# A change to a kernel

A Trainium2 kernel in raw Bass. Each change is traced through the code before it is run; then its result is given, and at the end why.

## The inputs

From the reference program:

~~~python
D_MODEL = 1024
BATCH = 1
SEQ = 128
DEPTH = 1
DEC_BATCH = 1
DEC_SEQ = 512
PAST_LEN = 128
GRID_W = 64
RMS_EPS = 1e-6
DN_HEADS = 8
DN_DK = 128
DN_DV = 128
DN_WK = DN_HEADS * DN_DK
DN_WV = DN_HEADS * DN_DV
DN_CONV = 3
DN_CHUNK = 64
NA_HEADS = 8
NA_HD = 64
NA_W = NA_HEADS * NA_HD
NA_KR = 8
NA_KC = 16
NA_QCB = 16
NA_SLAB = 32
NA_NCB = GRID_W // NA_QCB
FFN_HIDDEN = -(-8 * D_MODEL // (3 * 256)) * 256
OFF_Z = 2 * DN_WK + DN_WV
OFF_BETA = OFF_Z + DN_WV
OFF_A = OFF_BETA + 2 * DN_HEADS
OFF_NA = OFF_A + 2 * DN_HEADS
OFF_GATE = OFF_NA + 3 * NA_W
N_IN = OFF_GATE + 2 * D_MODEL
kernel_name = 'hybrid_deltanet_natten_dit_step'
_drawn_inputs = setup_inputs
def setup_inputs(seed: int = 0) -> dict:
    key = jax.random.key(seed)
    ks = jax.random.split(key, 26)
    f32 = jnp.float32
    D = D_MODEL
    def nrm(k, shape, s):
        return jax.random.normal(k, shape, f32) * s
    dt = jnp.exp(jax.random.uniform(ks[13], (DEPTH, 2, DN_HEADS), f32, math.log(1e-3), math.log(1e-1)))
    return {
        'x_prompt': nrm(ks[0], (BATCH, SEQ, D), 1.0),
        'x_sample': nrm(ks[1], (DEC_BATCH, DEC_SEQ, D), 1.0),
        'c': nrm(ks[2], (DEC_BATCH, D), 1.0),
        'cache_na_k': nrm(ks[3], (DEC_BATCH, DEPTH, PAST_LEN, NA_HEADS, NA_HD), 1.0),
        'cache_na_v': nrm(ks[4], (DEC_BATCH, DEPTH, PAST_LEN, NA_HEADS, NA_HD), 1.0),
        'state_dn': nrm(ks[5], (DEC_BATCH, DEPTH, 2, DN_HEADS, DN_DK, DN_DV), DN_DK ** -0.5),
        'c_ctx': nrm(ks[6], (D,), 1.0),
        'w_ada': nrm(ks[7], (DEPTH, D, 6 * D), 0.5 * D ** -0.5),
        'b_ada': nrm(ks[8], (DEPTH, 6 * D), 0.02),
        'norm1_g': 1.0 + nrm(ks[9], (DEPTH, D), 0.02),
        'w_in': nrm(ks[10], (DEPTH, D, N_IN), D ** -0.5),
        'dn_conv': nrm(ks[11], (DEPTH, DN_CONV, 2 * DN_WK + DN_WV), DN_CONV ** -0.5),
        'dn_a_log': jnp.log(jax.random.uniform(ks[12], (DEPTH, 2, DN_HEADS), f32, 1.0, 16.0)),
        'dn_dt_bias': dt + jnp.log(-jnp.expm1(-dt)),
        'dn_norm_g': 1.0 + nrm(ks[14], (DEPTH, DN_DV), 0.02),
        'w_pa': nrm(ks[15], (DEPTH, DN_WV, D), DN_WV ** -0.5),
        'na_qnorm_g': 1.0 + nrm(ks[16], (DEPTH, NA_HD), 0.02),
        'na_knorm_g': 1.0 + nrm(ks[17], (DEPTH, NA_HD), 0.02),
        'na_rpb': nrm(ks[18], (DEPTH, NA_HEADS, 2 * NA_KR - 1, 2 * NA_KC - 1), 0.1),
        'w_pb': nrm(ks[19], (DEPTH, NA_W, D), NA_W ** -0.5),
        'w_out': nrm(ks[20], (DEPTH, D, D), D ** -0.5),
        'norm2_g': 1.0 + nrm(ks[21], (DEPTH, D), 0.02),
        'ffn_w1': nrm(ks[22], (DEPTH, D, FFN_HIDDEN), D ** -0.5),
        'ffn_w3': nrm(ks[23], (DEPTH, D, FFN_HIDDEN), D ** -0.5),
        'ffn_w2': nrm(ks[24], (DEPTH, FFN_HIDDEN, D), FFN_HIDDEN ** -0.5),
    }
def setup_inputs(seed=0):
    import zlib
    import numpy as np
    out = dict(_drawn_inputs(seed))
    spreads = {}
    factors = {'cache_na_k': 5.32,
     'cache_na_v': 3.913,
     'state_dn': 6.653,
     'dn_norm_g': 26.873,
     'na_qnorm_g': 8.0,
     'na_knorm_g': 8.21,
     'na_rpb': 64.0,
     'norm2_g': 8.0}
    for name, (base, spread) in spreads.items():
        noise = np.random.default_rng([zlib.crc32(name.encode()), seed]).standard_normal(out[name].shape)
        drawn = base * np.exp(spread * noise) if base else spread * noise
        out[name] = jnp.asarray(drawn.astype(out[name].dtype))
    for name, factor in factors.items():
        out[name] = (out[name] * factor).astype(out[name].dtype)
    return out
~~~

## The kernel

This version passes the check below. Parts that the changes do not touch are left out, as marked.

~~~python
from contextlib import ExitStack
import numpy as np
import concourse.bass as bass
from concourse import mybir
F32 = mybir.dt.float32
F32R = mybir.dt.float32r
ACT = mybir.ActivationFunctionType
ALU = mybir.AluOpType
AX = mybir.AxisListType
ds = bass.ds
P = 128
D = 1024
KD = D // P
CTX, LAT = 128, 512
TOK = LAT + CTX
NT = TOK // P
CT = LAT // P
EPS = 1e-6
H, DK = 8, 128
U = 2 * NT
# ... lines 21 to 29 left out
GRID_W, ROWS = 64, 8
KR, KC = 8, 16
RPB = (2 * KR - 1) * (2 * KC - 1)
NEG = -1e30
NG, EG, NEG_EG, EK, GL, BETA = range(6)
NPRM = 6
LEVELS = (16,)
# ... lines 37 to 43 stand in the diff
    squares = np.stack([k <= i, k >= i, k > i, k < i, k == i, k + i >= 0, k // 16 == i // 16, k // 64 == i // 64], 1).astype(np.float32)
    row, col = np.arange(P)[:, None] % 32, np.arange(32)[None]
# ... lines 46 to 55 left out
    for cb in range(GRID_W // KC):
        q = cb * KC + np.arange(P)[:, None] % KC
        key = (cb - 1) * KC + np.arange(3 * KC)[None]
        first = np.clip(q - KC // 2, 0, GRID_W - KC)
        window[:, cb] = np.where((key >= first) & (key < first + KC), 0.0, NEG)
    return squares.reshape(P, -1), levels.reshape(P, -1), window.reshape(P, -1)
class Steps:
    def __init__(self, sem, names):
        self.sem, self.names, self.at = sem, names, {n: i + 1 for i, n in enumerate(names)}
        assert len(self.at) == len(names), names
        self.n, self.next, self.owed = len(names), 0, 0
    def done(self, ins, name):
        assert self.names[self.next % self.n] == name, (self.names[self.next % self.n], name)
        ins.then_inc(self.sem, 1 + self.owed)
        self.next, self.owed = self.next + 1, 0
    def pass_to(self, name):
        while self.names[self.next % self.n] != name:
            self.next, self.owed = self.next + 1, self.owed + 1
    def leave_out(self, name):
        assert self.names[self.next % self.n] == name
        self.next, self.owed = self.next + 1, self.owed + 1
    def settle(self, e):
        if self.next > self.owed:
            e.wait_ge(self.sem, self.next - self.owed)
        e.sem_inc(self.sem, self.owed)
        self.owed = 0
    def value(self, turn, name):
        return (turn + 1) * self.n + self.at[name]
    def after(self, name):
        return self.at[name]
def wait_apart(e, passed, *waits):
    values = [value if isinstance(value, int) else e.to_reg(value) for _, value in waits]
    e.wait_ge(passed, 1)
# ... lines 89 to 95 stand in the diff
    for s in range(NT):
        if s:
# ... lines 98 to 112 stand in the diff
EXT = list(range(2 * NE)) + [n for i in range(H - 3) for n in (NA_N + 2 * i, NA_N + 2 * i + 1, 2 * NE + i)]
EXT += list(range(NA_N + 2 * (H - 3), NE * (H - 1) + NE_LAST)) + [NA_N - 1]
assert sorted(EXT) == list(range(NE * (H - 1) + NE_LAST))
STRIPS = {"first": (0, "k", 1, "v", "z", 2), "mid": ("q", 0, "k", 1, "v", "z", 2), "last": (0, 1, 2, 3, 4, 5, "z", 6)}
# ... lines 117 to 120 left out
def strip_split(part, at):
# ... lines 122 to 128 stand in the diff
    names += ["X64", "XT diag", "Y5", "XT64", "lo 5", "P6", "lo z", "Y6", "taps"]
    for s in range(NT):
# ... lines 131 to 133 left out
        names += ["lo 6"] if s == NT - 1 else []
# ... lines 135 to 141 stand in the diff
PAIRS_OF_HEADS = G // 2
def key_tiles(c):
    if c == CT:
        return [], 3 * P, (3 * P, 4 * P)
    first, last = max(c - 1, 0), min(c + 1, CT - 1)
    at = P if last - first == 1 else 0
# ... lines 148 to 199 left out
POOL_STEPS = ["A", "dt"]
OPERANDS = ("A11", "S1", "S2", "A12", "S3", "S4", "A22")
# ... lines 202 to 206 left out
LAST = len(TURNS) - 1
UPS = [n for n, (kind, _) in enumerate(TURNS) if kind == "up"]
def round_of(n):
    kind, what = TURNS[n]
# ... lines 211 to 228 left out
        kind, what = TURNS[n]
# ... lines 230 to 243 left out
    late = ["B11 2", "D1 2"]
    for n in range(FIRST, LAST + 1):
        kind, what = TURNS[n]
# ... lines 247 to 270 left out
    soon, late = [], ["B11 2", "D1 2"]
    for n in range(FIRST, LAST + 1):
        more = [f"{o} {n + 1}" for o in OPERANDS] if n < LAST else []
# ... lines 274 to 295 left out
        for done, o in second if TURNS[n][1][1] == 1 else usual:
# ... lines 297 to 305 left out
def build(nc, A):
    top = ExitStack()
    with top:
        def sb(name, shape, stack=top, dtype=F32):
            return stack.enter_context(nc.sbuf_tensor(name, shape, dtype))
        def sem(name):
            return top.enter_context(nc.semaphore(name))
        def sb_rounded(name, shape, stack=top):
            with ExitStack() as same_place:
                plain = sb(name, shape, same_place)
            return plain, sb(name + "_r", shape, stack, F32R)
        sq_c = sb("sq_c", [P, NSQ, P])
# ... lines 318 to 329 left out
        ps = top.enter_context(nc.psum_tensor("ps", [P, 8, 512], F32))
        mid = top.enter_context(ExitStack())
# ... lines 332 to 336 left out
        IDN = sq_c[:, ID, :]
# ... lines 338 to 340 left out
        ROW16 = lv_c[:, 2 * len(LEVELS) + 1, 2:18]
# ... lines 342 to 395 left out
        raw = {k: sem(f"raw_{k}") for k in "qkv"}
        ld_e = sem("ld_e")
        strip_e = sem("strip_e")
        e_out = sem("e_out")
# ... lines 400 to 406 left out
        pe_dn = Steps(sem("pe_dn"), pe_steps())
        act_dn = Steps(sem("act_dn"), act_steps())
        dve_dn = Steps(sem("dve_dn"), dve_steps())
        pool_dn = Steps(sem("pool_dn"), POOL_STEPS)
# ... lines 411 to 477 left out
        WH = [WAH_r[:, (2 + i) * D:(3 + i) * D].rearrange("p (k c) -> p k c", k=KD) for i in range(2)]
# ... lines 479 to 484 left out
        rows = sb("rows", [P, 2, P], start)
# ... lines 486 to 495 left out
        squares = sqx[:, :, :].rearrange("p j c -> p (j c)")[:, 0:D]
        arow0 = squares.rearrange("p (j c) -> p j c", j=2)
        diag = rstd[:, :].rearrange("p (t c) -> p t c", t=NT)
# ... lines 499 to 506 left out
        dn = work.enter_context(ExitStack())
# ... lines 508 to 514 stand in the diff
        dt = sb("dt", [P, U, P], dn)
        Sc = sb("Sc", [P, 2, P], dn)
        rv = sb("rv", [P, 4, P], dn)
        rr, vn = rv[:, 0:2, :], rv[:, 2:4, :]
        tq = sb("tq", [P, 2, P], dn)
        ob = sb("ob", [P, 2, NT, P], dn)
# ... lines 521 to 527 stand in the diff
        bk = sb("bk", [P, 2, U], dn)
        dtm = dt
# ... lines 530 to 538 stand in the diff
        osum, osq, osc = ob[:, 0, :, :], ob[:, 0, :, :], ob[:, 1, :, :]
        oss = sb("oss", [P, NT], dn)
# ... lines 541 to 544 left out
        conv = sb("conv", [P, 3, TOK + 4], dn)
        msk = sb("msk", [P, 2, P], dn)
# ... lines 547 to 552 stand in the diff
        by_pair = WAf.rearrange("p (b c) -> p b c", b=2)
        qn = by_pair[:, :, 0:TOK]
# ... lines 555 to 580 left out
        LASTW, LASTW_r = ([w[:, 0, :, :], we, w[:, 1, :, :], w[:, 2, :, :], we, w[:, 2, :, :], we] for w, we in ((W, WE), (W_r, WE_r)))
        def raw_of(part, kind):
# ... lines 583 to 590 stand in the diff
            if isinstance(kind, str):
# ... lines 592 to 604 left out
        late = top.enter_context(ExitStack())
# ... lines 606 to 620 left out
        HT = TOK // 2
# ... lines 622 to 642 left out
        exact = t_big[:, :, :, :].rearrange("p t k c -> p (t k c)").rearrange("p (k c) -> p k c", k=KD)
        def blocks_of(flat, at, n=KD // 2):
# ... lines 645 to 705 left out
        def cells_at(g):
            return ROW_GROUP * ROW_GROUP * g * (g + 1) // 2
        def typed(t, lo=0, n=NT):
# ... lines 709 to 784 left out
            def head(h, strips_after_next):
                if strips_after_next:
                    strip_in("q", h + 2)
                else:
                    e.wait_ge(strip["q"], h + 2)
                    e.dma_start(LASTW[0], w_in[:, :, ds(OFF_NA + EXT[(h + 1) * NE] * P, P)]).then_inc(ld_w["q"], 16)
                extra_in(h, 1)
                extra_store(h, 0)
                ada_second(h)
                if strips_after_next:
                    strip_in("k", h + 2)
                extra_in(h, 2)
                extra_store(h, 1)
                rows_out(h)
                if strips_after_next:
                    strip_in("v", h + 2)
                states_out(h)
                opening(h + 1, strips_after_next)
                if strips_after_next:
                    extra_in(h + 1, 0)
                else:
                    e.wait_ge(strip_e, (h + 1) * NE + 1)
                    e.dma_start(LASTW[1], w_in[:, :, ds(OFF_NA + EXT[(h + 1) * NE + 1] * P, P)]).then_inc(ld_e, 16)
                extra_store(h, 2)
# ... lines 809 to 875 left out
            e.wait_ge(pe_dn.sem, pe_dn.value(last, "Y6"))
            e.wait_ge(dve_dn.sem, dve_dn.value(last, "Y6"))
# ... lines 878 to 892 left out
            e.wait_ge(pool_dn.sem, pool_dn.value(last, "A"))
# ... lines 894 to 964 left out
            def wait(steps, name):
                e.wait_ge(steps.sem, steps.after(name))
# ... lines 967 to 1014 left out
        def _(e):
# ... lines 1016 to 1058 left out
            def dense(big, small, k, bank=0):
                for i, (w, x) in enumerate(((big, h_big), (big, h_small), (small, h_big))):
                    for b, (a, n) in enumerate(HALVES):
                        m = e.matmul(ps[:, bank + b, 0:n], w[:, k, :], x[:, k, a:a + n], start=k == 0 and i == 0, stop=k == KD - 1 and i == 2, skip_group_check=True)
                return m
# ... lines 1064 to 1113 left out
            for d, t in ((0, CT), (1, CT), *((d, t) for d in range(2) for t in range(CT))):
                dst = ps[:, (5, 7)[d], t * P:(t + 1) * P] if t < CT else ps[:, 6, (2 + d) * P:(3 + d) * P]
# ... lines 1116 to 1118 left out
            e.wait_ge(raw["v"], 1)
            for d in range(2):
                for t in range(NT):
                    dst = ps[32 * d:32 * d + H, t // CT, (t % CT) * P:(t % CT + 1) * P]
# ... lines 1123 to 1132 left out
            e.wait_ge(raw["k"], 1)
            e.wait_ge(pro_lo, 5)
            for k in range(KD):
# ... lines 1136 to 1138 left out
                if k == 1:
                    e.wait_ge(dt_first, 1)
                    e.wait_ge(act_dn.sem, act_dn.value(-1, "square"))
# ... lines 1142 to 1150 stand in the diff
                fill = [(kind, k) for kind in STRIPS[part][:-2] for k in range(KD)]
                zfill = [("z", k) for k in range(KD)]
                order = STRIPS[part]
                def strip_mm(kind, k, bank=None):
                    if bank is None:
                        bank = 2 if kind == order[2] else 0
                    if k == 0 and part == "first" and kind == 0:
                        e.wait_ge(pro_lo, 6)
                    elif k == 0 and kind == STRIPS[part][0]:
# ... lines 1160 to 1166 stand in the diff
                    if kind == "z" and more:
                        e.wait_ge(raw["v"], h + 2)
# ... lines 1169 to 1177 stand in the diff
                        wait(dve_dn, "v ctx")
                    else:
                        i = order.index(kind)
                        of = order[i - 2] if i == 3 else order[i - 1]
                        if isinstance(of, str):
                            e.wait_ge(raw[of], h + 2)
                        else:
                            e.wait_ge(e_out, h * NE + (of + 2))
                def filler(queue, n):
                    for _ in range(min(n, len(queue))):
                        kind, k = queue.pop(0)
                        if k == 0:
                            sums_free(kind)
                        strip_mm(kind, k)
# ... lines 1192 to 1195 left out
                    "last": (12, 2, 2, 2, 2, 2, 2, 2, 3, 3, 4, 4)}[part]))
# ... lines 1197 to 1213 stand in the diff
                        src = kq[:, t, 0, :] if w == 0 else conv[:, 2, at:at + P]
# ... lines 1215 to 1228 stand in the diff
                        g, r = 32 * (u % 4), u // 4 * P
# ... lines 1230 to 1235 left out
                for n in (4, 5):
                    filler(fill, before[f"P{n}"])
                    wait(dve_dn, f"X{n - 1}")
                    wait(act_dn, "L diag" if n < 5 else "L pairs")
                    wide(f"P{n}", Xc, LNTd if n < 5 else LNTp)
                    if n == 4:
                        wait(act_dn, "kd")
                        pe_dn.done(ada_rows(4, 2 * P, WA, ld_wa[0:1], h * 16 + 16), "ada half")
                    filler(fill, before[f"turn P{n}"])
                    wait(act_dn, f"P{n}" if n < 5 else "P5 wide")
# ... lines 1246 to 1250 left out
                    else:
                        wait(act_dn, "P5")
# ... lines 1253 to 1260 left out
                wait_apart(e, vec_out, (act_dn.sem, act_dn.value(h, "Y5")), (dve_dn.sem, dve_dn.value(h, "Y5")))
                for u in (t + d * NT for t in range(NT) for d in range(2)):
                    lo, hi, d = (0, 64, 0) if u < NT else (64, 0, 1)
# ... lines 1264 to 1267 left out
                wait_apart(e, vec_out, (act_dn.sem, act_dn.value(h, "P6")), (dve_dn.sem, dve_dn.value(h, "P6")))
                for u in (t + d * NT for t in range(NT) for d in range(2)):
                    lo, hi, d = (0, 64, 0) if u < NT else (64, 0, 1)
# ... lines 1271 to 1278 left out
                for s in range(NT):
# ... lines 1280 to 1295 left out
                    for d in range(2):
# ... lines 1297 to 1302 left out
                        if s < NT - 1:
                            e.matmul(ps[:, (5, 7)[d], P:2 * P], kd[:, u, :], vn[:, d, :], start=True, stop=True, skip_group_check=True)
# ... lines 1305 to 1310 stand in the diff
                        wait(act_dn, f"v {NT - 1} b")
                        norm_rows()
                    if not more and k == KD // 2:
                        e.wait_ge(rows_kept, H * 4 * 16)
                        wait(dve_dn, f"o {NT - 1} b")
                        for s in range(4):
# ... lines 1317 to 1322 stand in the diff
                    e.wait_ge(act_na.sem, act_na.after("sq 0"))
# ... lines 1324 to 1327 left out
                        pe_na.done(m, f"sums {'qk'[j]} 0")
# ... lines 1329 to 1343 stand in the diff
            def three(bank, big, small, x_big, x_small, k, k_n):
# ... lines 1345 to 1370 left out
            def scores(j):
# ... lines 1372 to 1378 left out
                own = ckT[:, p % 2, :] if c < CT else kn[:, p % 2, LAT:TOK]
# ... lines 1380 to 1633 left out
        def _(e):
# ... lines 1635 to 1705 left out
            def silu(kind, turn):
                j = "qkv".index(kind)
                lat, ctx = conv[:, j, 1:1 + LAT], conv[:, j, 2 + LAT:2 + TOK]
# ... lines 1709 to 1714 left out
            def square(turn):
                e.wait_ge(act_dn.sem, act_dn.value(turn, "silu k"))
                act_dn.done(e.activation(sqkq[:, :, :, :], kq[:, :, :, :], ACT.Square), "square")
            def norm(turn):
                if turn < 0:
                    e.wait_ge(pe_dn.sem, pe_dn.value(turn, "norm"))
                    of_k, of_q = ps[:, 6, 0:NT], ps[:, 6, NT:2 * NT]
                else:
                    e.wait_ge(dve_dn.sem, dve_dn.value(turn, "squares"))
# ... lines 1724 to 1726 left out
            def decay(turn):
# ... lines 1728 to 1752 left out
            def extra_out(j, h, bank=0):
                e.wait_ge(strip_e, h * NE + (j + 2))
                e.wait_ge(st_e, h * (16 * NE) + 16 * (j + 1))
                if EXT[h * NE + j] >= NA_N:
                    for b, (a, n) in enumerate(HALVES):
                        m = e.activation(stage[:, a:a + n], ps[:, bank + b, 0:n], ACT.Tanh, scale=0.5)
                    m.then_inc(e_out, 1)
# ... lines 1760 to 1764 left out
                e.activation(stage[:, LAT:TOK], ps[:, bank + 1, LAT - HT:HT], ACT.Copy).then_inc(e_out, 1)
            act_dn.pass_to("silu v")
            silu("v", -1)
# ... lines 1768 to 1779 stand in the diff
                def big(at):
                    kind = strip_split(part, at)
                    if kind is None and at != "7":
                        act_dn.leave_out(f"hi {at}")
# ... lines 1784 to 1800 stand in the diff
                act_dn.done(m, "L32")
# ... lines 1802 to 1807 stand in the diff
                    extra_out(0, h)
# ... lines 1809 to 1813 left out
                wait(dve_dn, "v ctx")
# ... lines 1815 to 1821 left out
                def wide_out(name, done):
                    wait(pe_dn, f"{name} wide")
                    act_dn.done(e.activation(across, ps[:, 5, 0:3 * P].rearrange("p (r c) -> p r c", r=3), ACT.Copy), done)
                def strip_out(n):
                    kind = STRIPS[part][1 + n]
                    bank = 2 if n == 1 else 0
# ... lines 1828 to 1842 left out
                wait(pe_dn, "P5")
# ... lines 1844 to 1846 left out
                wait(pe_dn, "Y5")
                act_dn.done(e.activation(Yc[:, :, :], ps[:, 6, 0:U * 32].rearrange("p (u c) -> p u c", u=U), ACT.Copy), "Y5")
                wait(pe_dn, "ada rows")
                act_dn.done(e.activation(arow[:, 2 * P:4 * P], ps[:, 4, 0:2 * P], ACT.Copy), "ada rows")
                big("5")
                wait(pe_dn, "P6")
# ... lines 1853 to 1860 left out
                wait(pe_dn, "Y6")
                act_dn.done(e.activation(XT[0:64, 0:NT, 64:128], ps[0:64, 2, 0:NT * 64].rearrange("p (u c) -> p u c", u=NT), ACT.Copy), "Y6")
                for s in range(NT):
# ... lines 1864 to 1869 stand in the diff
                            wait(pe_dn, f"ks {s} {'fb'[d]}")
# ... lines 1871 to 1891 left out
                if more:
# ... lines 1893 to 1895 left out
                    wait(pool_dn, "A")
# ... lines 1897 to 1904 left out
                if not more:
                    e.wait_ge(ld_f0, 48)
                    wait(pool_dn, "A")
# ... lines 1908 to 1915 left out
                wait(dve_dn, "o scaled")
# ... lines 1917 to 1919 left out
                wait(act_dn, "o square")
# ... lines 1921 to 1927 stand in the diff
                    wait(pe_dn, "turn k v")
# ... lines 1929 to 1934 left out
                    act_na.done(e.activation(ss0, ss0, ACT.Exp, scale=-0.5), "1/rms 0")
# ... lines 1936 to 1942 stand in the diff
            def pa_hi_of(n):
# ... lines 1944 to 1964 left out
            e.wait_ge(pool_dn.sem, pool_dn.value(H - 1, "A"))
            e.wait_ge(st_S, 16 * 2 * H + 32)
            pa_hi_of(1)
            def wait(steps, name):
                e.wait_ge(steps.sem, steps.after(name))
# ... lines 1970 to 1984 left out
            def exps(g):
                _, _, (lo, hi) = key_tiles(UNITS[g][2])
                wait(dve_na, f"-max {g}")
                row = Sx[:, g % 4, lo:hi]
# ... lines 1989 to 2048 left out
            def wait(steps, name):
                e.wait_ge(steps.sem, steps.after(name))
# ... lines 2051 to 2224 left out
        def _(e):
# ... lines 2226 to 2244 left out
            def normed(p):
# ... lines 2246 to 2295 left out
            small_h(6)
# ... lines 2297 to 2302 stand in the diff
            e.memset(raws[:, :, 2 + TOK:4 + TOK], 0.0).then_inc(zero_done, 1)
# ... lines 2304 to 2306 left out
            def conv_piece(name, turn):
# ... lines 2308 to 2310 left out
                if name == kind + "0":
                    e.wait_ge(raw[kind], turn + 2)
# ... lines 2313 to 2322 left out
                dve_dn.done(e.tensor_copy(prm[:, :, :], params[:, ds(h, 1), :, :].rearrange("p o k u -> p (o k) u")), "prm")
            def row_scales(turn):
                e.wait_ge(act_dn.sem, act_dn.value(turn, "norm"))
                dve_dn.done(e.reciprocal(rn[:, :, :], nrm[:, :, :]), "1/norm")
                e.wait_ge(dve_dn.sem, dve_dn.value(turn, "1/norm"))
# ... lines 2328 to 2330 left out
                dve_dn.done(e.tensor_tensor(bko[:, 1, :, :], b2, rk, ALU.mult), "beta")
                e.wait_ge(dve_dn.sem, dve_dn.value(turn, "beta"))
                dve_dn.done(e.tensor_tensor(bko[:, 0, :, :], bko[:, 1, :, :], rk, ALU.mult), "bk")
                e.wait_ge(dve_dn.sem, dve_dn.value(turn, "bk"))
# ... lines 2335 to 2386 left out
            e.wait_ge(st_gc, 32)
# ... lines 2388 to 2394 stand in the diff
                def done(m, name):
                    dve_dn.done(m, name)
                def small(at):
                    kind = strip_split(part, at)
                    if kind is None and at != "7":
                        dve_dn.leave_out(f"lo {at}")
# ... lines 2401 to 2407 stand in the diff
                wait(dve_dn, "-beta", h - 1)
# ... lines 2409 to 2411 left out
                wait(dve_dn, "L")
# ... lines 2413 to 2419 stand in the diff
                done(e.tensor_scalar(Lown, L32[:, :, 0:16], OWN16[:, 0:1], None, ALU.mult), "L own")
# ... lines 2421 to 2435 stand in the diff
                done(e.tensor_tensor(vrow[:, 0:CT, :], ps[:, 3, :].rearrange("p (t c) -> p t c", t=CT), vb, ALU.mult), "v rows")
                done(e.tensor_scalar(vrow[:, CT, :], ps[:, 4, P:2 * P], nrm[:, 0, CT:CT + 1], None, ALU.mult), "v ctx")
                wait(pe_dn, "R")
                R = ps[:, 5:8, :].rearrange("p a c -> p (a c)")[:, 0:CELLS * U]
                for t in range(15):
# ... lines 2441 to 2443 left out
                    wait(dve_dn, f"lane {t - 1}" if t else "X one")
# ... lines 2445 to 2458 left out
                def turn_x(n):
                    wait(dve_dn, f"X{n}")
# ... lines 2461 to 2466 left out
                done(e.tensor_tensor(typed(Pc[:, :, :]), ps[:, 6, 0:U * 32].rearrange("p (d t c) -> p d t c", d=2, t=NT), mask, ALU.mult), "P4")
# ... lines 2468 to 2481 left out
                done(e.tensor_copy(X64[64:96, 0:NT, 32:64], Yc[64:96, NT:U, :]), "Y5")
# ... lines 2483 to 2488 left out
                done(e.tensor_copy(P6c[0:64, 0:NT, :], ps[0:64, 6, 0:NT * 64].rearrange("p (u c) -> p u c", u=NT)), "P6")
                small("z")
                wait(pe_dn, "Y6")
                done(e.tensor_copy(XT[64:128, NT:U, 0:64], ps[64:128, 3, 0:NT * 64].rearrange("p (u c) -> p u c", u=NT)), "Y6")
# ... lines 2493 to 2538 left out
                wait(dve_dn, "o sum")
                done(e.tensor_tensor(osc[:, :, :], osum[:, :, :], rn[:, 1, :].unsqueeze(2).to_broadcast([P, NT, P]), ALU.mult), "o scaled")
# ... lines 2541 to 2546 stand in the diff
                    done(e.tensor_tensor(own, ps[:, 6, 0:2 * NT * 32].rearrange("p (i c) -> p i c", c=32), diagonal, ALU.mult), "own squares")
                    wait(dve_dn, "own squares")
                    done(e.tensor_reduce(nrm[:, :, :].rearrange("p w t -> p t w"), own.rearrange("p (t w) c -> p t w c", w=2), AX.X, ALU.add), "squares")
                else:
                    dve_dn.pass_to("1/o norm")
                wait(act_dn, "o norm")
                done(e.reciprocal(orn[:, :], orm[:, :]), "1/o norm")
# ... lines 2554 to 2560 stand in the diff
                wait(pe_dn, "turn o")
                wait(act_dn, "silu z")
                oh = oT[:, ds(h, 1), :].rearrange("p o c -> p (o c)")
                e.scalar_tensor_tensor(oT[:, ds(h, 1), 0:LAT].rearrange("p o c -> p (o c)"), ps[:, 0, :], cols[:, DNG:DNG + 1], zs[:, 0:LAT], ALU.mult, ALU.mult)
# ... lines 2565 to 2571 stand in the diff
            def scaled_q(p, rows_):
                wait(act_na, f"1/rms {p}")
                if p == 1:
                    e.wait_ge(strip_e, NE * (H - 1) + NE_LAST + 1)
# ... lines 2576 to 2579 left out
            e.wait_ge(pe_dn.sem, pe_dn.value(H - 1, "ada rows"))
            scaled_q(0, ss0)
            scaled_k(0, ss0)
            def o_small(k):
                e.wait_ge(oT_hi, k + 1)
                e.wait_ge(pa_read, k + 1)
                e.tensor_tensor(oT_r[:, k, :], oT[:, k, :], h_small[:, k, :], ALU.subtract).then_inc(oT_lo, 1)
            def pa_lo_of(n):
                e.wait_ge(pa_hi, n)
                e.tensor_tensor(pa_small[n % 2], pa_slot[n % 2], pa_big[:, n % 2, :, :], ALU.subtract).then_inc(pa_lo, 1)
# ... lines 2590 to 2622 left out
            def scaled_P(g):
# ... lines 2624 to 2627 left out
                row = Sx[:, g % 4, lo:hi]
# ... lines 2629 to 2708 left out
            def wait(steps, name):
                e.wait_ge(steps.sem, steps.after(name))
# ... lines 2711 to 2996 left out
            def head(h, more):
                def wait(steps, name, turn=h):
                    e.wait_ge(steps.sem, steps.value(turn, name))
                wait(dve_dn, "X3")
                wait(pe_dn, "turn o", h - 1)
                wait(act_dn, "kq")
                wait(act_dn, "decay", h - 1)
                pool_dn.done(e.tensor_tensor(typed(AT[:, :, :]), kqs[:, :, 1, :].unsqueeze(1).to_broadcast([P, 2, NT, P]), typed(dtm[:, :, :]), ALU.mult), "A")
                if more:
                    wait(pool_dn, "A")
                    wait(dve_dn, "lo 3")
                    decays(h + 1)
                else:
                    pool_dn.pass_to("A")
# ... lines 3011 to 3013 left out
            e.wait_ge(pe_dn.sem, pe_dn.value(H - 1, "Y6"))
            e.wait_ge(dve_dn.sem, dve_dn.value(H - 1, "Y6"))
# ... lines 3016 to 3035 left out
            def wait(steps, name):
                e.wait_ge(steps.sem, steps.after(name))
# ... lines 3038 to 3069 left out
    A = {n: nc.dram_tensor("in_" + n, a.shape, mybir.dt.from_np(a.dtype), kind="ExternalInput").ap() for n, a in arrays.items()}
    for name, shape in _OUTS:
        A[name] = nc.dram_tensor("out_" + name, shape, F32, kind="ExternalOutput").ap()
# ... lines 3073 to 3075 left out
~~~

## The check

Each version is built for the chip and then run in the instruction-level simulator with its race detector on. The run must end, and the outputs must be finite and agree with the reference within bounds. A version can fail by a data race, a semaphore race, a deadlock, NaN or inf, wrong values, a read of memory that it has not written, or a refusal by the build. The simulator fills memory that was never written with NaN and refuses most reads of bytes that still belong to an earlier tile. The race detector takes semaphore waits and drains, with what follows from them, as order. Queue order serves between TensorE's matmuls and transposes, except in the row-tile case below; on another engine it does not order a compute instruction's write after an earlier compute instruction's read, whatever the distance. It also counts as data races, when nothing orders them, two engines on one PSUM bank and 32-partition quadrant, reads included; two matmuls from different row tiles of one tiling mode into one bank and quadrant; and two Pool instructions in which different Q7 cores both read or both write the same 16 partitions, the cores being counted from each operand's start partition. A wait on an engine's compute instruction covers its earlier compute instructions. Most reads of SBUF or PSUM bytes last written under another tensor's name are refused, padding included.

## Change 1, to the kernel above

~~~diff
--- before.py
+++ after.py
@@ -37,7 +37,7 @@
 LE, GE, GT, LT, ID, ONE, SIXTEEN = range(7)
 NSQ = 7
 ROW_GROUP = 3
-CELLS = 9 * 15
+CELLS = 9 * 15 + 1
 PAIRS = GT
 def shape_constants():
     k, i = np.arange(P)[:, None], np.arange(P)[None]
@@ -89,7 +89,7 @@
     for (sem, _), value in zip(waits, values):
         e.wait_ge(sem, value)
 def pe_steps():
-    names = ["kq", "turn k v", "R"]
+    names = ["turn k v", "R"]
     for n in (4, 5):
         names += [f"P{n} wide"] + (["ada half"] if n == 4 else []) + [f"P{n}", f"Y{n} wide"] + (["ada rows"] if n == 5 else []) + [f"Y{n}"]
     names += ["P6", "Y6"]
@@ -98,15 +98,16 @@
             names += [f"ks {s} {d}" for d in "fb"]
         names += [f"y {s} {d}" for d in "fb"]
         names += [f"av {s} {d}" for d in "fb"]
-    return names + ["norm", "turn o"]
+    return names + ["norm", "kq", "turn o"]
 def act_steps():
-    names = ["kq", "hi 1", "L32", "L diag", "hi 2", "L pairs", "kd", "hi 2 late", "P4", "hi 3", "ada half", "Y4", "hi 4", "P5 wide", "P5", "Y5 wide", "Y5", "ada rows", "hi 5", "P6", "hi z", "decay", "Y6"]
+    names = ["kq", "L32", "L diag", "hi 1", "hi 2", "L pairs", "kd", "hi 2 late", "P4", "hi 3", "ada half", "Y4", "hi 4", "P5 wide", "P5", "Y5 wide", "Y5", "ada rows", "hi 5", "P6", "hi z", "decay", "Y6"]
     for s in range(NT):
+        names += ["hi 7"] if s == NT - 1 else []
         if s:
             names += [f"qs {s} {d}" for d in "fb"]
         names += [f"v {s} {d}" for d in "fb"]
         names += ["hi 6"] + [f"state {d}" for d in "fb"] if not s else []
-    return names + ["silu q", "silu k", "square", "silu z", "silu v", "o square", "o norm", "norm", "hi 7"]
+    return names + ["silu q", "silu k", "square", "silu z", "silu v", "o square", "o norm", "norm"]
 NE, NE_LAST = 3, 7
 assert (NE * (H - 1) + NE_LAST) * P == 3 * NA_W + 2 * D
 NA_N = 3 * NA_W // P
@@ -122,7 +123,7 @@
     return STRIPS[part][SPLIT[part].index(at) + 1] if at in SPLIT[part] else None
 CONV_AT = {0: (("q0",), ("q1",)), 1: (("q",), ("k0",)), 2: (("k1",), ("k",)), 3: (("v0",), ("v1",)), 4: (("v",), ())}
 def dve_steps():
-    names = ["L", "L32", "X one", "L own", "L16", "V", "lo 1", "v rows", "v ctx"]
+    names = ["L", "L32", "L own", "L16", "L16 big", "L16 small", "V", "X one", "lo 1", "v rows", "v ctx"]
     for t in range(15):
         names += [f"term {t}", f"lane {t}"] + {6: ["lo 2"], 9: ["lo 2 late"]}.get(t, [])
     names += ["X3", "XT3", "P4", "lo 3", "X4", "XT4", "lo 4"]
@@ -135,7 +136,7 @@
         names += [f"S {s} {d}" for d in "fb"] if 0 < s < NT - 1 else []
         names += [f"o {s} {d}" for d in "fb"]
         names += [f"conv {n}" for n in CONV_AT[s][1]]
-    return names + ["o sum", "o scaled", "prm", "own squares", "squares", "1/o norm", "o normed", "lo 7", "1/norm", "beta", "bk", "-beta", "o out"]
+    return names + ["o sum", "o scaled", "prm", "lo 7", "own squares", "squares", "1/o norm", "o normed", "1/norm", "beta", "bk", "-beta", "o out"]
 NU = 2 * NT
 UNITS = [(p, hh, c) for p in range(KP) for c in range(NT) for hh in range(2)]
 G = len(UNITS)
@@ -508,7 +509,7 @@
         kq = sb("kq", [P, NT, 2, P], dn)
         zs = sb("zs", [P, TOK], dn)
         sqkq = sb("sqkq", [P, NT, 2, P], dn)
-        V = sb("V", [P, U, CELLS], dn)
+        V_r = sb("V_r", [P, 2, U, CELLS], dn, F32R)
         vrow = sb("vrow", [P, NT, P], dn)
         kd = sb("kd", [P, U, P], dn)
         gm = sb("gm", [P, U, P], dn)
@@ -521,7 +522,7 @@
         prm = sb("prm", [P, NPRM, U], dn)
         GCB = sb("GCB", [P, 2, TOK], dn)
         Xc = sb("Xc", [P, U, 32], dn)
-        Pc = sb("Pc", [P, U, 32], dn)
+        Pc, Pc_r = sb_rounded("Pc", [P, U, 32], dn)
         taps = sb("taps", [P, 3, 3], dn)
         nrm = sb("nrm", [P, 2, NT], dn)
         rn = sb("rn", [P, 2, NT], dn)
@@ -530,9 +531,10 @@
         kqs = sqkq
         AT = gm
         Yc = sb("Yc", [P, U, 32], dn)
-        across = V[:, :, :].rearrange("p u c -> p (u c)")[:, 0:3 * P].rearrange("p (r c) -> p r c", r=3)
+        across = zs[:, 0:3 * P].rearrange("p (r c) -> p r c", r=3)
         P6c = sb("P6c", [P, NT, 64], dn)
         L32, Lown = Pc, Yc[:, :, 0:16]
+        L16s_r = Pc_r[:, :, :].rearrange("p u c -> p (u c)").rearrange("p (d s c) -> p d s c", d=2, s=2)
         lanes = P6c[:, :, :].rearrange("p t c -> p (t c)")
         L16, X16, X16n = lanes[:, 0:16 * U], lanes[:, 16 * U:32 * U], lanes[:, 0:15 * U]
         S = sb("S", [P, 2, P], dn)
@@ -547,6 +549,8 @@
         X64 = sb("X64", [P, NT, 64], dn)
         XT = sb("XT", [P, U, P], dn)
         heads_rows = sb("heads_rows", [P, 4 * P], dn)
+        sixteen = sb("sixteen", [P, P], dn, F32R)
+        WH.append(sb("WH_more", [P, KD, P], dn, F32R)[:, :, :])
         dn.close()
         na = work.enter_context(ExitStack())
         f0 = W[:, :, :, :].rearrange("p s k c -> p (s k c)")[:, 0:3 * TOK].rearrange("p (j c) -> p j c", j=3)
@@ -583,8 +587,10 @@
             return W[:, slot[kind], :, :] if isinstance(kind, str) else (LASTW[kind] if part == "last" else WE)
         def small_of(part, kind):
             return W_r[:, slot[kind], :, :] if isinstance(kind, str) else (LASTW_r[kind] if part == "last" else WE_r)
-        def big_of(part, kind, odd):
-            return WH[(STRIPS[part].index(kind) + odd) % 2]
+        def first_of(h):
+            return (len(STRIPS["first"]) + (h - 1) * len(STRIPS["mid"]) if h else 0) % len(WH)
+        def big_of(part, kind, at):
+            return WH[(STRIPS[part].index(kind) + at) % len(WH)]
         def arrival(part, kind, h):
             if kind == "z":
                 return ld_w["z"], h * 16 + 16
@@ -1142,9 +1148,11 @@
                     for i in range(2 * NT):
                         m = norm_mm(i)
                     pe_dn.done(m, "norm")
-            pe_dn.pass_to("kq")
-            pe_dn.settle(e)
-            def head(h, part, odd=0):
+            def products(h):
+                for t in range(NT):
+                    m = e.matmul(ps[:, 5 + t // 2, (t % 2) * 256:(t % 2) * 256 + 256], kq[:, t, 0, :], kq[:, t, :, :], start=True, stop=True, skip_group_check=True)
+                pe_dn.done(m, "kq")
+            def head(h, part):
                 more = part != "last"
                 def wait(steps, name, turn=h):
                     e.wait_ge(steps.sem, steps.value(turn, name))
@@ -1160,7 +1168,7 @@
                         wait(dve_dn, "lo 7", h - 1)
                     elif k == 0:
                         wait(dve_dn, f"lo {split_of(part, kind)}")
-                    m = dense(big_of(part, kind, odd), small_of(part, kind), k, bank)
+                    m = dense(big_of(part, kind, first_of(h)), small_of(part, kind), k, bank)
                     if k == KD - 1:
                         m.then_inc(strip_e if isinstance(kind, int) else strip[kind], 1)
                 def sums_free(kind):
@@ -1169,9 +1177,7 @@
                     elif kind == "z":
                         e.wait_ge(e_out, h * NE + NE_LAST)
                     elif kind == order[0]:
-                        if kind == "q" or not more:
-                            e.wait_ge(e_out, h * NE + 1)
-                        else:
+                        if part == "first":
                             e.wait_ge(raw["q"], h + 2)
                     elif kind == order[2]:
                         wait(act_dn, "kd")
@@ -1197,17 +1203,15 @@
                 assert KD + sum(before.values()) == len(fill)
                 if part == "first":
                     wait(act_dn, "norm", h - 1)
-                else:
-                    wait(dve_dn, "own squares", h - 1)
-                wait(dve_dn, f"o {NT - 1} b", h - 1)
-                for t in range(NT):
-                    m = e.matmul(ps[:, 5 + t // 2, (t % 2) * 256:(t % 2) * 256 + 256], kq[:, t, 0, :], kq[:, t, :, :], start=True, stop=True, skip_group_check=True)
-                pe_dn.done(m, "kq")
+                    wait(dve_dn, f"o {NT - 1} b", h - 1)
+                    products(h)
+                    pe_dn.pass_to("turn k v")
+                    e.wait_ge(raw["q"], 2)
+                wait(dve_dn, "o out", h - 1)
+                if part != "first":
+                    filler(fill, 2)
+                    e.wait_ge(e_out, h * NE + 1)
                 wait(act_dn, "silu v", h - 1)
-                if part == "first":
-                    e.wait_ge(raw["q"], 2)
-                else:
-                    e.wait_ge(e_out, h * NE + 1)
                 for w in range(2):
                     for t in range(NT):
                         at = 1 + t * P + (t == CT)
@@ -1215,14 +1219,14 @@
                         dst = ps[:, 2 + w, t * P:(t + 1) * P] if t < CT else ps[:, 4, w * P:(w + 1) * P]
                         m = e.transpose(dst, src, IDN)
                 pe_dn.done(m, "turn k v")
-                wait(dve_dn, "o out", h - 1)
-                filler(fill, KD)
+                filler(fill, KD if part == "first" else KD - 2)
                 wait(act_dn, "kq")
                 wait(dve_dn, "V")
-                cells = V[:, :, :].rearrange("p u c -> p (u c)")
-                for b in range(3):
-                    n = min(512, U * CELLS - b * 512)
-                    m = e.matmul(ps[:, 5 + b, 0:n], sq_c[:, SIXTEEN, :], cells[:, b * 512:b * 512 + n], start=True, stop=True, skip_group_check=True)
+                half = NT * CELLS
+                for lo, hi in ((0, 512), (512, half), (half, 1024), (1024, 2 * half)):
+                    for s in range(2):
+                        cells = V_r[:, lo // half, s * NT:(s + 1) * NT, :].rearrange("p u c -> p (u c)")[:, lo % half:hi - lo // half * half]
+                        m = e.matmul(ps[:, 5 + lo // 512, lo % 512:lo % 512 + hi - lo], sixteen[:, :], cells, start=s == 0, stop=s == 1, skip_group_check=True)
                 pe_dn.done(m, "R")
                 def wide(name, one, other):
                     for u in range(U):
@@ -1305,6 +1309,13 @@
                         m = e.matmul(ps[:, (5, 7)[d], 0:P], AT[:, u, :], vn[:, d, :], start=True, stop=True, skip_group_check=True)
                         pe_dn.done(m, f"av {s} {'fb'[d]}")
                 filler(zfill, 99)
+                def turn_o():
+                    wait(act_dn, "silu z")
+                    wait(dve_dn, "o normed")
+                    for t in range(NT):
+                        dst = ps[:, 0, t * P:(t + 1) * P] if t < CT else ps[:, 1, 0:P]
+                        m = e.transpose(dst, osum[:, t, :], IDN)
+                    pe_dn.done(m, "turn o")
                 for k in range(KD):
                     if more and k == KD // 2:
                         wait(act_dn, "square")
@@ -1317,6 +1328,11 @@
                             m = e.matmul(ps[:, 7, 272 + 2 * H * s:272 + 2 * H * (s + 1)], heads_rows[:, s * P:(s + 1) * P], SEL, start=True, stop=True, skip_group_check=True)
                         m.then_inc(mods_mm, 1)
                     strip_mm((NE if more else NE_LAST) - 1, k, 2)
+                    if more and k == KD // 2:
+                        wait(dve_dn, "own squares")
+                        wait(dve_dn, f"o {NT - 1} b")
+                        products(h + 1)
+                        turn_o()
                 if not more:
                     pe_dn.pass_to("turn o")
                     e.wait_ge(ld_pairs, 16)
@@ -1329,15 +1345,11 @@
                     for j in range(2):
                         m = e.matmul(ps[:, 4, j * P:(j + 1) * P], sq_c[:, PAIRS, :], sq0[:, j, LAT:TOK], start=True, stop=True, skip_group_check=True)
                     pe_na.done(m, "sums c 0")
-                wait(act_dn, "silu z")
-                wait(dve_dn, "o normed")
-                for t in range(NT):
-                    dst = ps[:, 0, t * P:(t + 1) * P] if t < CT else ps[:, 1, 0:P]
-                    m = e.transpose(dst, osum[:, t, :], IDN)
-                pe_dn.done(m, "turn o")
+                if not more:
+                    turn_o()
             head(0, "first")
             for h in range(1, H - 1):
-                head(h, "mid", (h - 1) % 2)
+                head(h, "mid")
             head(H - 1, "last")
             def wait(steps, name):
                 e.wait_ge(steps.sem, steps.after(name))
@@ -1768,12 +1780,17 @@
             act_dn.pass_to("norm")
             norm(-1)
             e.wait_ge(ba_act, 5)
-            act_dn.pass_to("kq")
-            act_dn.settle(e)
             raw_out("q", 2, 2)
             opening_big(WH[0], WE, ld_e, 16)
             e.wait_ge(zrow_done, 2)
-            def head(h, part, odd=0):
+            def products_out(h):
+                e.wait_ge(pe_dn.sem, pe_dn.value(h - 1, "kq"))
+                e.wait_ge(pool_dn.sem, pool_dn.value(h - 1, "A"))
+                for b in range(3):
+                    n = 2 if b < 2 else 1
+                    m = e.activation(kqs[:, 2 * b:2 * b + n, :, :], ps[:, 5 + b, 0:n * 256].rearrange("p (t w c) -> p t w c", t=n, w=2), ACT.Copy)
+                act_dn.done(m, "kq")
+            def head(h, part):
                 more = part != "last"
                 def wait(steps, name, turn=h):
                     e.wait_ge(steps.sem, steps.value(turn, name))
@@ -1784,17 +1801,10 @@
                         return
                     e.wait_ge(*(arrival(part, kind, h) if kind is not None else (ld_w["q"], h * 16 + 48)))
                     src = raw_of(part, kind) if kind is not None else W[:, slot["q"], :, :]
-                    dst = big_of(part, kind, odd) if kind is not None else WH[(len(STRIPS[part]) + odd) % 2]
+                    dst = big_of(part, kind, first_of(h)) if kind is not None else WH[first_of(h + 1)]
                     act_dn.done(e.activation(dst, src, ACT.Copy), f"hi {at}")
-                wait(pe_dn, "kq")
-                wait(pool_dn, "A", h - 1)
-                for b in range(3):
-                    n = 2 if b < 2 else 1
-                    m = e.activation(kqs[:, 2 * b:2 * b + n, :, :], ps[:, 5 + b, 0:n * 256].rearrange("p (t w c) -> p t w c", t=n, w=2), ACT.Copy)
-                act_dn.done(m, "kq")
-                big("1")
-                if not more:
-                    e.preload_act_table_set("exp_and_others")
+                if part == "first":
+                    products_out(h)
                 wait(dve_dn, "L")
                 for q in (2, 3):
                     m = e.activation(L32[q * 32:q * 32 + 32, :, :], LNT[q * 32:q * 32 + 32, :, q * 32:q * 32 + 32], ACT.Copy)
@@ -1802,6 +1812,9 @@
                 for q in range(4):
                     m = e.activation(LNTd[q * 32:q * 32 + 32, :, q * 32:q * 32 + 32], LNT[q * 32:q * 32 + 32, :, q * 32:q * 32 + 32], ACT.Copy)
                 act_dn.done(m, "L diag")
+                big("1")
+                if not more:
+                    e.preload_act_table_set("exp_and_others")
                 if part == "mid":
                     raw_out("q", h + 2)
                 else:
@@ -1864,6 +1877,10 @@
                     tile = ((CT, CT), (0, 3), (1, 2), (2, 1), (3, 0))[s]
                     if s == NT - 1:
                         e.preload_act_table_set("silu_and_others")
+                        if more:
+                            big("7")
+                        else:
+                            act_dn.leave_out("hi 7")
                     if s:
                         for d in range(2):
                             u = d * NT + tile[d]
@@ -1921,7 +1938,7 @@
                 act_dn.done(e.activation(orm[:, :], oss[:, :], ACT.Sqrt, bias=epsc[:, 0:1], scale=1.0 / DK), "o norm")
                 if more:
                     norm(h)
-                    big("7")
+                    products_out(h + 1)
                 else:
                     act_dn.pass_to("kq")
                     e.preload_act_table_set("natural_log_exp_and_others")
@@ -1936,7 +1953,7 @@
                 extra_out((NE if more else NE_LAST) - 1, h, 2)
             head(0, "first")
             for h in range(1, H - 1):
-                head(h, "mid", (h - 1) % 2)
+                head(h, "mid")
             head(H - 1, "last")
             def o_big(k):
                 e.activation(h_small[:, k, :], oT[:, k, :], ACT.Copy).then_inc(oT_hi, 1)
@@ -2297,6 +2314,7 @@
             small_h(7)
             opening_kind("v", 4)
             e.wait_ge(ld_ba, 16 * 8)
+            e.tensor_copy(sixteen[:, :], sq_c[:, SIXTEEN, :])
             e.tensor_scalar(msk[:, :, :], sq_c[:, LE:GE + 1, :], 1.0, -NEG, ALU.subtract, ALU.mult).then_inc(zero_done, 1)
             e.memset(raws[:, :, 0:1], 0.0)
             e.memset(raws[:, :, 1 + LAT:2 + LAT], 0.0)
@@ -2388,7 +2406,7 @@
             dve_dn.pass_to("L")
             dve_dn.settle(e)
             opening_small(WE_r, WE, WH[0], 6)
-            def head(h, part, odd=0):
+            def head(h, part):
                 more = part != "last"
                 def wait(steps, name, turn=h):
                     e.wait_ge(steps.sem, steps.value(turn, name))
@@ -2401,7 +2419,7 @@
                         return
                     wait(act_dn, f"hi {at}")
                     raw_w, low = (raw_of(part, kind), small_of(part, kind)) if kind is not None else (W[:, slot["q"], :, :], W_r[:, slot["q"], :, :])
-                    big = big_of(part, kind, odd) if kind is not None else WH[(len(STRIPS[part]) + odd) % 2]
+                    big = big_of(part, kind, first_of(h)) if kind is not None else WH[first_of(h + 1)]
                     done(e.tensor_tensor(low, raw_w, big, ALU.subtract), f"lo {at}")
                 wait(act_dn, "kq")
                 wait(act_dn, "decay", h - 1)
@@ -2413,7 +2431,6 @@
                 for q in (0, 1):
                     m = e.tensor_copy(L32[q * 32:q * 32 + 32, :, :], LNT[q * 32:q * 32 + 32, :, q * 32:q * 32 + 32])
                 done(m, "L32")
-                done(e.tensor_copy(X16.rearrange("p (u c) -> p u c", u=U), ROW16.unsqueeze(1).to_broadcast([P, U, 16])), "X one")
                 wait(act_dn, "L32")
                 wait(dve_dn, "L32")
                 L16c = L16.rearrange("p (u c) -> p u c", u=U)
@@ -2421,15 +2438,22 @@
                 wait(dve_dn, "L own")
                 done(e.scalar_tensor_tensor(L16c, L32[:, :, 16:32], OWN16[:, 1:2], Lown, ALU.mult, ALU.add), "L16")
                 wait(dve_dn, "L16")
-                cells = V[:, :, :].rearrange("p u c -> p (u c)")
+                exact = L16.rearrange("p (d c) -> p d c", d=2)
+                done(e.tensor_copy(L16s_r[:, :, 0, :], exact), "L16 big")
+                wait(dve_dn, "L16 big")
+                done(e.tensor_tensor(L16s_r[:, :, 1, :], exact, L16s_r[:, :, 0, :], ALU.subtract), "L16 small")
+                wait(dve_dn, "L16 small")
+                if part == "first":
+                    e.memset(V_r[:, :, :, CELLS - 1:CELLS].bitcast(F32), 0.0)
                 for g in range(5):
                     w = ROW_GROUP * (g + 1)
                     for d in range(2):
-                        out = V[:, d * NT:(d + 1) * NT, cells_at(g):cells_at(g) + ROW_GROUP * w].rearrange("p t (a b) -> p t a b", b=w)
-                        own = L16.rearrange("p (u c) -> p u c", c=16)[:, d * NT:(d + 1) * NT, (w - 2, 15 - w)[d]:(w + 1, 18 - w)[d]]
+                        out = V_r[:, d, :, cells_at(g):cells_at(g) + ROW_GROUP * w].rearrange("p u (a b) -> p u a b", b=w)
+                        own = L16s_r[:, d, :, :].rearrange("p s c -> p (s c)").rearrange("p (u c) -> p u c", c=16)[:, :, (w - 2, 15 - w)[d]:(w + 1, 18 - w)[d]]
                         row = ROW16[:, (0, 16 - w)[d]:(w, 16)[d]]
-                        m = e.tensor_tensor(out, own.unsqueeze(3).to_broadcast([P, NT, ROW_GROUP, w]), row.unsqueeze(1).unsqueeze(1).to_broadcast([P, NT, ROW_GROUP, w]), ALU.mult)
+                        m = e.tensor_tensor(out, own.unsqueeze(3).to_broadcast([P, U, ROW_GROUP, w]), row.unsqueeze(1).unsqueeze(1).to_broadcast([P, U, ROW_GROUP, w]), ALU.mult)
                 done(m, "V")
+                done(e.tensor_copy(X16.rearrange("p (u c) -> p u c", u=U), ROW16.unsqueeze(1).to_broadcast([P, U, 16])), "X one")
                 small("1")
                 wait(pe_dn, "turn k v")
                 vb = nrm[:, 0, 0:CT].unsqueeze(2).to_broadcast([P, CT, P])
@@ -2541,6 +2565,7 @@
                 if more:
                     wait(act_dn, f"v {NT - 1} b")
                     prm_of(h + 1)
+                    small("7")
                     wait(pe_dn, "norm")
                     own = P6c[:, :, :].rearrange("p t c -> p (t c)").rearrange("p (i c) -> p i c", c=32)
                     diagonal = lv_c[:, 2 * len(LEVELS), :].unsqueeze(1).to_broadcast([P, 2 * NT, 32])
@@ -2554,7 +2579,6 @@
                 wait(dve_dn, "1/o norm")
                 done(e.tensor_tensor(osum[:, :, :], osc[:, :, :], orn[:, :].unsqueeze(2).to_broadcast([P, NT, P]), ALU.mult), "o normed")
                 if more:
-                    small("7")
                     row_scales(h)
                 else:
                     dve_dn.pass_to("o out")
@@ -2565,7 +2589,7 @@
                 done(e.scalar_tensor_tensor(oT[:, ds(h, 1), LAT:TOK].rearrange("p o c -> p (o c)"), ps[:, 1, 0:CTX], cols[:, DNG:DNG + 1], zs[:, LAT:TOK], ALU.mult, ALU.mult), "o out")
             head(0, "first")
             for h in range(1, H - 1):
-                head(h, "mid", (h - 1) % 2)
+                head(h, "mid")
             head(H - 1, "last")
             def wait(steps, name):
                 e.wait_ge(steps.sem, steps.after(name))
~~~

### Trace

1. Hunks in order.
- `CELLS` 135 → 136.
- `pe_steps`: "kq" moves to between "norm" and "turn o".
- `act_steps`: "hi 1" after "L diag", "hi 7" into s = 4.
- `dve_steps`: "L16 big", "L16 small" added; "X one" and "lo 7" moved.
- `V` becomes `V_r` [P,2,10,136] F32R; `Pc` gains the alias `Pc_r`; `across` moves onto `zs`; `L16s_r` is a view of `Pc_r`; new `sixteen` and a third `WH` slot.
- `first_of`, `big_of`: ring of three.
- PE: `products` (banks 5–7), opening `pass_to`/`settle` removed, head reordered (2 early fillers), R as 8 matmuls, `turn_o` (banks 0, 1) moved into the last strip loop.
- ACT: `products_out`, `big("1")`, `big("7")` moved.
- DVE: `sixteen` copy, big/small split, pad memset, V products, `small("7")` moved.

2. Step counters. PE prologue does "norm" of turn −1; `products(0)` then does "kq", the next name. `pass_to("turn k v")` owes 1 for "turn o" of turn −1, paid at "turn k v" of turn 0. Previously `settle` paid it before head 0. Who waits on it? Pool: `wait(pe_dn, "turn o", h - 1)` after "X3", which follows R and so "turn k v". The increment jumps over that value in one instruction, so only one increment meets it. DVE's printed `wait(pe_dn, "turn o")` is for turn h. ACT: "norm"(−1) is the last name, then `products_out(0)` does "kq" of turn 0. In a head, `norm(h)` then `products_out(h + 1)` gives "kq" of turn h+1. In the last head `pass_to("turn o")` skips "norm" and "kq". The asserts agree with the lists.

3. `products_out(h+1)` waits `pe_dn.value(h, "kq")`, which PE marks inside head h, and `pool_dn.value(h, "A")`, which covers Pool's read of `kqs`. `kqs = sqkq`; the "norm" matmuls that follow "square" precede "kq" on PE, so the overwrite is ordered. Banks 5–7 before `products(h+1)`: "own squares" covers DVE's read of bank 6, "o 4 b" covers the o and S reads, and `wait(act_dn, f"v {NT - 1} b")` before `norm_rows()` covers ACT. R waits `act_dn "kq"` before reusing 5–7.

4. Cycle among the moved waits? `turn_o` in head h needs DVE "o normed". That needs ACT "o norm", DVE "lo 7" (ACT "hi 7", earlier at s = 4) and PE "norm" (already issued). ACT "o norm" precedes `norm(h)` and `products_out`. `extra_out(2, h, 2)` follows, waiting on `strip_e`, which PE raises after k = 7. No instruction waits on a later one.

5. Ring. First has 6 strips: `first_of(0)=0`, `first_of(1)=6%3=0`, `first_of(2)=13%3=1`, `first_of(7)=48%3=0`. "hi 7" in head 0 writes WH[0], last used by index 3 ("v"). In head 1 it writes WH[1], used by index 4 ("v"), with z on slot 2 and strip 2 on slot 0. The v strip lies in `fill`, its last blocks issued at s = 0 or just before it, and ACT's `raw_out("v", h + 2)` waits on `strip["v"]` before "hi 7". Other bigs now overwrite the slot of the strip three back instead of two back, an earlier reader. "lo 7" writes `W_r[slot["q"]]`, whose q-strip readers ended early in the head.

6. Removed wait in `sums_free(order[0])`. For mid and last, `filler(fill, 2)` writes banks 0–1 before `e.wait_ge(e_out, h * NE + 1)`. Which readers touch banks 0–1? The last `extra_out` reads banks 2–3. "o out"(h−1), waited just above, covers DVE's reads of 0 and 1. The z strip's readers precede "silu z", which `turn_o` waited on. The transposes into banks 2–4 still stand behind the `e_out` wait. Does `turn_o` at k = 4 disturb the open group? That strip accumulates in banks 2–3, and `turn_o` writes 0–1.

7. R. half = 680. Ranges: bank 5 0:512 (d0 cells 0:512); bank 6 0:168 (d0 512:680); bank 6 168:512 (d1 0:344); bank 7 0:336 (d1 344:680). The second group's `start` in bank 6 clears bits only. The Trainium skill (PSUM — Partial Sum Buffer) states that `first_mm` keeps the data, and the first group is already closed. All widths are even. Layout is u·136 with u = d·5+t, matching `[0:CELLS * U]`. In `V_r[:, d]`, index u = s·5+t matches `L16s_r` (s, t, 16). big + small restores the value through a 0/1 matrix.

8. Pad cell 135: memset in head 0, before "V", disjoint from cells 0:135 (`cells_at(5)` = 135). It writes through `.bitcast(F32)` bytes that an F32R matmul reads. The Trainium skill does not say whether the build refuses that. `sixteen` is written by DVE long before "V", which PE waits on.

9. Alias `Pc`/`Pc_r`. "L16 big" writes `Pc_r` after `wait(dve_dn, "L16")`, which covers the reads of `L32 = Pc`. It reads back under `Pc_r`; both halves are written. "P4" rewrites all of `typed(Pc)` before `Pc` is read; it follows PE "P4", hence R, hence "V". The next head's L32 copies write all four quadrants. "L16 small" mixes F32 and F32R inputs, a form step 5's `low = raw_w − big` also takes. "X one" after "V" writes `X16`, disjoint from `L16`, and is awaited at t = 0.

10. `across` on `zs`. ACT writes `zs[:, 0:384]` at "P4" after `wait(pe_dn, "P4 wide")`. The old reader is DVE "o out"(h−1); PE waits on it at the head's top, so the order follows. Later ACT writes `zs` in "silu z" after its own writes and PE's reads of `across`; it has waited on PE "Y6", which follows `wait_apart` on ACT "Y5" and DVE "Y5". That closes it. In head 0, were `zs` bytes in use by an earlier tensor? The `dn` stack's overlap with prologue tensors is left out.

11. Space. `V` 5400 B → 10880 B (+5480), `sixteen` +512, `WH_more` +4096: 10088 B per partition. Tensors after `V_r` shift by about 5480 B. The total cannot be formed, and which `na`/`late` tensors or prologue tensors now overlap is left out. `sixteen` is written in the DVE prologue, where such an overlap would matter.

12. `big("1")` moves later, after "L diag". PE's strip index 1 waits "lo 1", which waits "hi 1". The KD−2 fillers before R finish strip 0 only, so R is not held. In the last head, `leave_out("hi 7")` is paid at "qs 4 f", and DVE skips "lo 7" by `pass_to("1/o norm")`. PE's `wait(dve_dn, "lo 7", h - 1)` refers to h−1 ≤ 6, always done.

13. Weighing. No printed line yields a certain fault. The riskiest new access is the early filler into banks 0–1, closed by `wait(dve_dn, "o out", h - 1)` placed just above it. Next is `products(h + 1)` into bank 6, closed by `wait(dve_dn, "own squares")`. Open points are the bitcast memset and the shifted SBUF overlaps. The forecast is a pass, held with modest confidence.

Verdict before the run: it passes the check (chance of passing: 57 in 100).

### Result

The version passed the check. It also gave the right result on a Trainium2 chip.

## Why change 1 passed

A near version read memory that it had not written, or went out of bounds:

~~~text
RuntimeError: Attempt to read data for sbuf tensor V_r (id: 43) accessed memory that's potentially conflicting with
  - V (line 311, 
~~~

From that version to this one:

~~~diff
--- before.py
+++ after.py
@@ -510,5 +510,5 @@
         zs = sb("zs", [P, TOK], dn)
         sqkq = sb("sqkq", [P, NT, 2, P], dn)
-        V, V_r = sb_rounded("V", [P, 2, U, CELLS], dn)
+        V_r = sb("V_r", [P, 2, U, CELLS], dn, F32R)
         vrow = sb("vrow", [P, NT, P], dn)
         kd = sb("kd", [P, U, P], dn)
@@ -532,5 +532,5 @@
         AT = gm
         Yc = sb("Yc", [P, U, 32], dn)
-        across = V[:, :, :, :].rearrange("p d u c -> p (d u c)")[:, 0:3 * P].rearrange("p (r c) -> p r c", r=3)
+        across = zs[:, 0:3 * P].rearrange("p (r c) -> p r c", r=3)
         P6c = sb("P6c", [P, NT, 64], dn)
         L32, Lown = Pc, Yc[:, :, 0:16]
@@ -2445,5 +2445,5 @@
                 wait(dve_dn, "L16 small")
                 if part == "first":
-                    e.memset(V[:, :, :, CELLS - 1:CELLS], 0.0)
+                    e.memset(V_r[:, :, :, CELLS - 1:CELLS].bitcast(F32), 0.0)
                 for g in range(5):
                     w = ROW_GROUP * (g + 1)
~~~

The weakest place is the pad cell of `V_r`. `CELLS` is now 136, and the V products fill only cells 0:135 (`cells_at(5)` = 9·5·6/2 = 135). The R matmuls read all 4·680 columns of `V_r`, so cell 135 is read too, and only the head-0 memset writes it.

The deciding rule comes from the check and the message: most reads of bytes last written under another tensor's name are refused. The passing version has a single name, with `V_r = sb("V_r", ..., F32R)` and `e.memset(V_r[:, :, :, CELLS - 1:CELLS].bitcast(F32), 0.0)`.

The near version allocated `V, V_r = sb_rounded(...)` and set the pad through `V`. A read of `V_r` then conflicted with `V`. The message names the two tensors but not the instruction; likely an R matmul reaching cell 135. `across` also wrote there under `V`, 384 of 2720 elements. The next head's products rewrite those under `V_r`, except pad positions 135 and 271. Moving `across` to `zs` removes that second write; DVE's "o out" read of `zs` is ordered by PE's `wait(dve_dn, "o out", h - 1)`.

`Pc`/`Pc_r` keeps the alias safely, because "L16 big" and "L16 small" write all 320 elements under `Pc_r` before they are read. The near version on a chip: not run.

The trace in hindsight. Steps 8 to 10 held the deciding places. Step 8 traced the pad memset but asked only about build refusal, not the tensor name; step 13 ranked the banks 0–1 filler riskiest instead.

Step 9 is false in "a form step 5's `low = raw_w − big` also takes": step 5 contains no such line; it stands in `small(at)`.

Left-out lines carried step 2 (DVE prologue), step 6 (readers of the z strip), step 9 (DVE's wait on PE "P4"; the L32 copies themselves are printed), step 10 (`zs` overlap) and step 11 (space total).

The simulator pass and chip run settle the bitcast memset, the 10088 B growth and the shifted overlaps for this build.

To carry over. When a buffer gets an F32R alias or a padding cell, check that every byte a matmul reads, pad included, was last written under the name it is read by, and that no scratch view writes it under the other name between that write and the read.
